# A change to a kernel

A Trainium2 kernel in Tile. Each change is traced through the code before it is run; then its result is given, and at the end why.

## The inputs

From the reference program:

~~~python
D_MODEL = 1024
BATCH = 1
SEQ = 512
DEPTH = 1
N_Q_HEADS = 16
N_KV_HEADS = 2
HEAD_DIM = 64
Q_PER_KV = N_Q_HEADS // N_KV_HEADS
WINDOW = 128
BLOCK = 128
ROPE_THETA = 500000.0
ROPE_DIM = HEAD_DIM // 4
ATTN_W = N_Q_HEADS * HEAD_DIM
KV_W = N_KV_HEADS * HEAD_DIM
CONV_CH = D_MODEL
CONV_WIDTH = 31
D_FF = 2816
PLE_DIM = 256
EPS = 1e-6
NEG_INF = -1e30
SPLIT_SIZES = (ATTN_W, KV_W, KV_W, 2 * CONV_CH, 2 * D_MODEL)
D_IN = sum(SPLIT_SIZES)
CHUNK = 64
MIX_WIDTH = D_MODEL
POOL_WIDTH = MIX_WIDTH // 2
POOL_WINDOWS = (2, 4, 8, 16)
POOL_GROUPS = len(POOL_WINDOWS)
POOL_GROUP_DIM = POOL_WIDTH // POOL_GROUPS
DN_WIDTH = MIX_WIDTH - POOL_WIDTH
DN_HEADS = 4
DN_HEAD_DIM = DN_WIDTH // DN_HEADS
CONV_K = 4
IN_COLS = POOL_WIDTH + 4 * DN_WIDTH + 2 * DN_HEADS
MEM_LEN = 256
XA_HEADS = 4
XA_HEAD_DIM = D_MODEL // XA_HEADS
D_FF_2 = 4 * D_MODEL
_drawn_inputs = setup_inputs
def setup_inputs(seed=0):
    out = dict(first_inputs(seed))
    for name, value in second_inputs(seed + 1).items():
        if name != "x":
            out[name + "_2"] = value
    return out
def setup_inputs(seed=0):
    import zlib
    import numpy as np
    out = dict(_drawn_inputs(seed))
    spreads = {}
    factors = {'q_norm': 8.0,
     'k_norm': 8.0,
     'sinks': 8.0,
     'dw_b': 4.417,
     'conv_ln_g': 2.899,
     'conv_ln_b': 8.0,
     'ffn2_norm': 2.922,
     'ple_gate_norm': 5.893,
     'a_log_2': 3.201,
     'dt_bias_2': 8.0,
     'dn_out_norm_g_2': 4.824,
     'norm_xattn_g_2': 8.0,
     'mem_norm_g_2': 8.0,
     'norm_mlp_g_2': 7.014}
    for name, (base, spread) in spreads.items():
        noise = np.random.default_rng([zlib.crc32(name.encode()), seed]).standard_normal(out[name].shape)
        drawn = base * np.exp(spread * noise) if base else spread * noise
        out[name] = __import__('jax').numpy.asarray(drawn.astype(out[name].dtype))
    for name, factor in factors.items():
        out[name] = (out[name] * factor).astype(out[name].dtype)
    return out
~~~

## The kernel

This version passes the check below. Parts that the changes do not touch are left out, as marked.

~~~python
import math
from contextlib import ExitStack
import numpy as np
import concourse.bass as bass
import concourse.tile as tile
from concourse import mybir
F32 = mybir.dt.float32
F32R = mybir.dt.float32r
AF = mybir.ActivationFunctionType
ALU = mybir.AluOpType
AX = mybir.AxisListType
P = 128
S = 512
D = 1024
ND = D // P
EPS = 1e-6
# ... lines 17 to 21 left out
    ("norm_mix_g_2", 8), ("pool_scale_2", 4), ("conv_w_2", 48), ("a_log_2", 16), ("dt_bias_2", 16),
    ("dn_out_norm_g_2", 1), ("norm_xattn_g_2", 8), ("mem_norm_g_2", 8), ("norm_mlp_g_2", 8),
    ("final_norm_g_2", 8),
]
VOFF, _o = {}, 0
for _n, _c in VEC_COLS:
    VOFF[_n] = _o
    _o += _c
NVEC = _o
CST_COLS = [
    ("ident", 128), ("ones", 128), ("bd64", 128), ("amask", 512), ("ropec", 512), ("ropes", 512),
    ("half", 2), ("triu", 128), ("gt", 128), ("cnt", 64), ("eps", 1),
]
COFF, _o = {}, 0
for _n, _c in CST_COLS:
# ... lines 37 to 42 stand in the diff
MIX_ORDER += [40, 41]
XA_ORDER = [("w_xk_2", m) for m in range(3)]
for _h in range(4):
    for _m in (2 * _h, 2 * _h + 1):
        XA_ORDER.append(("w_xq_2", _m))
        if 3 + _m < 8:
            XA_ORDER.append(("w_xk_2", 3 + _m))
    XA_ORDER += [("w_xv_2", 2 * _h), ("w_xv_2", 2 * _h + 1)]
def unit_plan():
    plan = []
    def add(name, ids, nb=8):
        for i in ids:
            plan.append((name, i, nb))
    def ffn(tag):
# ... lines 57 to 86 left out
class Kern:
    def __init__(self, ctx, tc, a, out, plan):
# ... lines 89 to 91 left out
        self.pc = pool("cst", bufs=1)
        self.pb = pool("big", bufs=1)
        self.pt = pool("tmp", bufs=1)
        self.pw = pool("wts", bufs=1)
        self.dr = pool("dram", bufs=1, space=bass.MemoryType.DRAM)
        self.ps = pool("psum", bufs=1, space=bass.MemoryType.PSUM)
# ... lines 98 to 100 left out
        self.bg = []
    def nm(self, s):
        self.n += 1
        return f"{s}_{self.n}"
    def big(self, s, dt=F32):
        return self.pb.tile([P, 8, S], dt, tag="b16", name=self.nm(s), bufs=5)
    def c5(self, s, bufs=10):
        return self.pm.tile([P, 542], F32, tag="c5", name=self.nm(s), bufs=bufs)
    def t2(self, s, dt=F32, cols=S, tag="t2", bufs=6):
        pool = self.pm if tag == "qs" else self.pt
        return pool.tile([P, cols], dt, tag=tag, name=self.nm(s), bufs=bufs)
    def mm(self):
        return self.ps.tile([P, S], F32, tag="mm", name=self.nm("mm"), bufs=self.MM)
    def pd(self):
        return self.pq.tile([P, S], F32, tag="pd", name=self.nm("pd"), bufs=self.PD)
    def phase(self, name, pd=4):
        ctx, self.PD = ExitStack(), pd
        self.pm = ctx.enter_context(self.tc.tile_pool(name=name, bufs=1))
        self.pq = ctx.enter_context(self.tc.tile_pool(name=name + "_ps", bufs=1, space=bass.MemoryType.PSUM))
        return ctx
    def sm(self):
        return self.ps.tile([P, S], F32, tag="sm", name=self.nm("sm"), bufs=4 - self.MM)
# ... lines 123 to 125 left out
    def ccol(self, name, lo=0, n=None):
        o = COFF[name] + lo
        n = n if n is not None else dict(CST_COLS)[name]
        return self.cst[:, o:o + n]
    AHEAD_DMA, AHEAD_SPLIT, BOOST, MM = 4, 2, 400, 3
    def w_dma(self, i, parts=1):
# ... lines 132 to 134 left out
        st = self.pw.tile([P, nb * P], F32, tag="wst", name=self.nm("wst"), bufs=2)
        self.staged[i] = st
        n = nb * P // parts
        for p in range(parts):
            self.nc.sync.dma_start(st[:, p * n:p * n + n], self.a[name][idx][:, p * n:p * n + n])
    def w_split(self, i, parts=1):
# ... lines 141 to 144 left out
        st = self.staged[i]
        h = self.pw.tile([P, nb * P], F32R, tag="wh", name=self.nm("wh"), bufs=3)
        l = self.pw.tile([P, nb * P], F32R, tag="wl", name=self.nm("wl"), bufs=3)
        self.split_[i] = (h, l)
        n = nb * P // parts
        for p in range(parts):
            c = slice(p * n, p * n + n)
            r = self.nc.scalar.copy(h[:, c], st[:, c])
            self.nc.vector.tensor_tensor(out=l[:, c], in0=st[:, c], in1=h[:, c].bitcast(F32), op=ALU.subtract)
# ... lines 154 to 159 left out
    def w_get(self, name, idx):
# ... lines 161 to 164 left out
        self.staged.pop(i)
        return self.split_.pop(i)
    def tick(self):
        live = []
        for g in self.bg:
            try:
                next(g)
                live.append(g)
            except StopIteration:
                pass
        self.bg = live
    def drain(self):
        while self.bg:
# ... lines 178 to 180 left out
    def mm3(self, ps, h, l, xh, xl, first, last):
        mm = self.nc.tensor.matmul
        self.last_mm = mm(ps, h, xh, start=first, stop=False)
        mm(ps, h, xl, start=False, stop=False)
        mm(ps, l, xh, start=False, stop=last)
    def unit(self, name, idx, xs, evac, N=S, fill=0, mid=None, ps=None):
        self.mark(f"{name}/{idx}")
        wh, wl = self.w_get(name, idx)
        ps = ps or self.mm()
        nb = len(xs)
        for k, (xh, xl) in enumerate(xs):
            sl = slice(k * P, k * P + P)
# ... lines 193 to 197 left out
        with self.tc.high_priority(offset=self.BOOST):
# ... lines 199 to 219 left out
        for wh, wl, ps, evac in begun:
# ... lines 221 to 233 left out
    def split(self, h, l, src, col=None):
        nc = self.nc
        if col is None:
            nc.scalar.copy(h, src)
            nc.vector.tensor_tensor(out=l, in0=src, in1=h.bitcast(F32), op=ALU.subtract)
        else:
            nc.scalar.activation(h, src, AF.Copy, scale=col)
            nc.vector.scalar_tensor_tensor(out=l, in0=src, scalar=col, in1=h.bitcast(F32),
                                           op0=ALU.mult, op1=ALU.subtract)
    def rsqrt(self, ps, n, out, N=S, after=None):
# ... lines 244 to 249 left out
        nc.scalar.activation(r0, lnv, AF.Exp, scale=-0.5)
# ... lines 251 to 253 left out
    def small(self, s, n=16):
        return self.pm.tile([P, n], F32, tag=s, name=self.nm(s))
    def rsqrt_small(self, v, out, tag, after=None):
        nc = self.nc
        n = v.shape[-1]
        lnv, r0 = (self.small(tag + k, n) for k in ("ln", "r0"))
        ln = nc.scalar.activation(lnv[:], v, AF.Ln)
        if after is not None:
            self.preload("natural_log_exp_and_others", after, ln)
        nc.scalar.activation(r0[:], lnv[:], AF.Exp, scale=-0.5)
        nc.vector.tensor_tensor(out=lnv[:], in0=r0[:], in1=r0[:], op=ALU.mult)
        nc.vector.scalar_tensor_tensor(out=lnv[:], in0=v, scalar=-0.5, in1=lnv[:], op0=ALU.mult, op1=ALU.mult)
        nc.vector.scalar_tensor_tensor(out=out, in0=lnv[:], scalar=1.5, in1=r0[:], op0=ALU.add, op1=ALU.mult)
    def preload(self, table, after, before):
        ld = self.nc.scalar.preload_act_table_set(table)
# ... lines 269 to 275 left out
    def feed(self, acc, x, last, N=S):
        nc = self.nc
        if not acc:
            pool = self.pt if acc is self.acc else self.pm
            acc.append(pool.tile([P, S], F32, tag="ss", name=self.nm("ss"))[:, :N])
# ... lines 281 to 283 left out
        self.last_sq = nc.scalar.square(sq, x)
# ... lines 285 to 287 left out
        ps = ps or self.sm()
        self.nc.tensor.matmul(ps[:, :N], self.ccol("ones"), acc[0], start=True, stop=True)
# ... lines 290 to 309 left out
    def lazy_R(self, acc, **k):
        st = []
# ... lines 312 to 316 left out
    def scaled(self, ps, R, tag="t2", bufs=6, N=S):
# ... lines 318 to 342 left out
    def ffn(self, tag, gnext, early=False):
        nc = self.nc
        ctx, held = self.phase(tag + "p"), []
        getR = self.lazy_R(self.acc)
        xs = self.xs()
        for lo, hi in ((0, 8), (8, 16), (16, 22)):
# ... lines 349 to 375 left out
            hs = [(hh[:, k, :], hl[:, k, :]) for k in range(n)]
# ... lines 377 to 393 left out
        ps = self.pd()
# ... lines 395 to 413 left out
    def q_chain(self, c, ps):
        nc = self.nc
        tt = nc.vector.tensor_tensor
# ... lines 417 to 420 left out
        tt(out=rot[:], in0=src[:], in1=self.rcg, op=ALU.mult)
        tt(out=sh[:], in0=sh[:], in1=self.rsg, op=ALU.mult)
        tt(out=rot[:], in0=rot[:], in1=sh[:], op=ALU.add)
        self.split(self.qh[:, c, :], self.ql[:, c, :], rot[:])
        yield
        ps = self.pd()
        sq = self.t2("sq")
        for n in range(4):
            blk = slice(n * P, n * P + P)
            nc.tensor.transpose(ps[:, blk], src[:, blk], self.ccol("ident"))
        self.last_sq = nc.scalar.square(sq[:], ps[:])
# ... lines 432 to 458 left out
        ps = self.pd()
        for b in range(4):
            nc.tensor.transpose(ps[:, b * P:(b + 1) * P], vT[:, b * P:(b + 1) * P], self.ccol("ident"))
# ... lines 462 to 465 left out
    def attn_a(self, grp, b):
# ... lines 467 to 471 left out
        st = self.pm.tile([P, 20], F32, tag="st", name=self.nm("st"), bufs=3)
        mx, nm, sm, es, rc = (st[:, 4 * i:4 * i + 4] for i in range(5))
        for hf in range(2):
            ps = self.pd()
            for par in range(2):
                qs = (slice(None), 2 * grp + hf, slice(b * P, b * P + P))
                kk = (slice(None), g, par, slice(k0, k0 + 256))
                self.mm3(ps[:, par * 256:par * 256 + 256], self.qh[qs], self.ql[qs],
                         self.kph[kk], self.kpl[kk], True, True)
            for par in range(2):
                j = 2 * hf + par
                nc.vector.tensor_tensor_reduce(
                    out=s[:, j, :], in0=ps[:, par * 256:par * 256 + 256], in1=mask, op0=ALU.add, op1=ALU.max,
                    scale=1.0, scalar=-3.0e38, accum_out=mx[:, j:j + 1])
# ... lines 486 to 490 left out
        for j in range(4):
            nc.scalar.activation(s[:, j, :], s[:, j, :], AF.Exp, bias=nm[:, j:j + 1],
                                 scale=qr[:, j:j + 1], accum_out=sm[:, j:j + 1])
# ... lines 494 to 510 left out
                nc.tensor.transpose(ps[:, j * P:j * P + P], s[:, j, kb * P:kb * P + P], self.ccol("ident"))
# ... lines 512 to 517 left out
        ps = self.sm()
# ... lines 519 to 527 left out
    def attention(self):
        steps = [(grp, b) for grp in range(4) for b in range(4)]
        live = []
        while steps or live:
# ... lines 532 to 537 left out
            live = [e for e in live if e[0] < 3]
# ... lines 539 to 584 left out
        ps = self.pd()
        nc.tensor.matmul(ps[:], self.ccol("ones"), self.s1[:], start=True, stop=True)
# ... lines 587 to 598 left out
        for _ in range(self.LN_WAIT):
            yield
        ps = self.pd()
        nc.tensor.matmul(ps[:], self.ccol("ones"), ss[:], start=True, stop=True)
# ... lines 603 to 620 left out
    def mix(self, gnext):
# ... lines 622 to 626 left out
        self.kph = self.pm.tile([P, 2, 2, S], F32R, tag="kph", name="kph")
        self.kpl = self.pm.tile([P, 2, 2, S], F32R, tag="kpl", name="kpl")
        self.vpad = self.pm.tile([P, 4, 2, 2, P], F32, tag="vpad", name="vpad")
        self.negs = self.small("negs")
# ... lines 631 to 633 left out
        run = lambda g: self.bg.append(g)
# ... lines 635 to 641 left out
        for c in range(ND):
            t = self.t2("tcb", tag="qs", bufs=4)
            def ev_cb(ps):
                z = ps if c else self.scaled(ps, getR())
                nc.scalar.activation(t[:], z[:], AF.Tanh, scale=0.5)
# ... lines 647 to 657 left out
        self.q2, self.q_r = self.small("q2", 64), {}
        self.bg.append(self.attention())
        tgd = self.dr.tile([P, 8, S], F32, tag="tgd", name="tgd")
        for i in MIX_ORDER:
            def ev_gb(ps):
                t = self.t2("gb")
                nc.scalar.activation(t[:], ps[:], AF.Tanh, scale=0.5)
# ... lines 665 to 669 left out
        for m in range(ND):
            self.unit("w_in", 26 + m, xn, lambda ps: nc.scalar.activation(a[:, m, :], ps[:], AF.Tanh, scale=0.5),
                      fill=F[3])
            if m == self.LN_AT:
                self.take((1000, 1000), None)
                self.bg.append(self.layer_norm())
# ... lines 676 to 683 left out
        def ev_c(m):
            def ev(ps):
                tg = self.t2("tg", tag="qs", bufs=4)
                nc.sync.dma_start(tg[:], tgd[:, m, :])
                nc.vector.scalar_tensor_tensor(out=tg[:], in0=tg[:], scalar=1.0, in1=ps[:],
                                               op0=ALU.add, op1=ALU.mult)
                nc.vector.tensor_tensor(out=tg[:], in0=tg[:], in1=a[:, m, :], op=ALU.add)
                self.split(mh[:, m, :], ml[:, m, :], tg[:])
# ... lines 692 to 701 left out
    def ple(self, gnext):
        nc = self.nc
        ctx = self.phase("plep")
        pr = self.pm.tile([P, 2, S], F32, tag="pr", name="pr")
        ph = self.pm.tile([P, 2, S], F32R, tag="ph", name="ph")
        pl = self.pm.tile([P, 2, S], F32R, tag="pl", name="pl")
        nc.sync.dma_start(pr[:], self.a["pT"])
        for k in range(2):
            self.split(ph[:, k, :], pl[:, k, :], pr[:, k, :])
        es, acc, getR = [], [], self.lazy_R(self.acc)
        for m in range(ND):
            def ev(ps):
                e = self.c5("e", 8)[:, :S]
                (nc.vector.tensor_copy if m > 4 else nc.scalar.copy)(e, ps[:])
                self.feed(acc, e, m == ND - 1)
                es.append(e)
            self.unit("ple_proj", m, [(ph[:, k, :], pl[:, k, :]) for k in range(2)], ev)
        getE, xs = self.lazy_R(acc, ps=self.pd()), self.xs()
# ... lines 720 to 735 left out
    def bc(self, col, n):
        return col.rearrange("p (a c) -> p a c", c=1).to_broadcast([P, n, P])
    def msk(self, name):
        return self.ccol(name).rearrange("p (a c) -> p a c", a=1).to_broadcast([P, 4, P])
    def dn(self, s):
        return self.pm.tile([P, 4, P], F32, tag=s, name=self.nm(s), bufs=4)
    def gates(self, bar):
        nc = self.nc
        v, tt = nc.vector, nc.vector.tensor_tensor
        yield
        yield
        ps = self.sm()
        for n in range(4):
            nc.tensor.transpose(ps[:, n * P:(n + 1) * P], bar[:, n * P:(n + 1) * P], self.ccol("ident"))
        pv = ps[:].rearrange("p (n c) -> p n c", n=4)
        v4 = lambda t: t[:].rearrange("p (n h) -> p n h", n=4)
        beta, y, w, e, s2, p = (self.small(k) for k in ("beta", "gy", "gw", "ge", "gs2", "gp"))
        v.tensor_scalar(out=v4(beta), in0=pv[:, :, 0:4], scalar1=-1.0, scalar2=80.0, op0=ALU.mult, op1=ALU.min)
        tt(out=v4(y), in0=pv[:, :, 32:36], in1=self.vcol("dt_bias_2", 0, 16).rearrange("p (n h) -> p n h", n=4),
           op=ALU.add)
        v.scalar_tensor_tensor(out=w[:], in0=y[:], scalar=-1.0, in1=y[:], op0=ALU.mult, op1=ALU.max)
        nc.scalar.activation(e[:], w[:], AF.Exp, scale=-1.0)
        nc.scalar.activation(beta[:], beta[:], AF.Exp)
# ... lines 759 to 762 left out
        tt(out=e[:], in0=e[:], in1=w[:], op=ALU.mult)
        tt(out=s2[:], in0=e[:], in1=e[:], op=ALU.mult)
# ... lines 765 to 770 left out
        nc.scalar.activation(e[:], self.vcol("a_log_2", 0, 16), AF.Exp)
        g = self.small("gg")
        v.scalar_tensor_tensor(out=g[:], in0=y[:], scalar=-1.0, in1=e[:], op0=ALU.mult, op1=ALU.mult)
        yield
        yield
        ps = self.sm()
        nc.tensor.matmul(ps[:, 0:16], self.ccol("triu"), g[:], start=True, stop=True)
        nc.tensor.matmul(ps[:, 16:32], self.ccol("gt"), g[:], start=True, stop=True)
        bg, kd = self.small("gbg"), self.small("gkd")
        nc.scalar.activation(bg[:], ps[:, 0:16], AF.Exp)
        nc.scalar.activation(kd[:], ps[:, 16:32], AF.Exp)
        tt(out=bg[:], in0=bg[:], in1=beta[:], op=ALU.mult)
        self.g_beta, self.g_g, self.g_bg, self.g_kd = beta, g, bg, kd
        self.g_last = self.small("glast")
    def conv4(self, raw, ch, out):
        nc = self.nc
        w = lambda j: self.vcol("conv_w_2", ch * 4 + j, 1)
        nc.scalar.activation(out, raw[:, 3:515], AF.Copy, scale=w(3))
# ... lines 789 to 795 stand in the diff
        sq = self.t2("sq")
        for n in range(4):
            blk = slice(n * P, n * P + P)
            nc.tensor.transpose(ps[:, blk], chunk[:, blk], self.ccol("ident"))
        for n in range(4):
# ... lines 801 to 822 stand in the diff
        kT = lambda h: self.kq[:, h, blk]
        qT = lambda h: self.kq[:, 4 + h, blk]
# ... lines 825 to 858 stand in the diff
        for h in range(4):
# ... lines 860 to 913 stand in the diff
                mm(packed(ps[:, h * H:h * H + H], l), A1[:, h, :], halves(U[:, h, :], l, 1), start=True, stop=True)
            if l < 6:
                nc.gpsimd.memset(A1[:], 0.0)
            u_odd = U[:].rearrange("p h (b two w) -> p (h b) two w", two=2, w=1 << l)[:, :, 1, :]
# ... lines 918 to 929 stand in the diff
            mm(ps[:, hs(h)], U[:, h, :], st["u"][:, h, :], start=True, stop=True)
        nc.scalar.copy(st["u"], r3(ps[:]))
        ps = self.pd()
        for h in range(4):
            mm(ps[:, hs(h)], st["w"][:, h, :], U[:, h, :], start=True, stop=True)
        nc.scalar.activation(st["w"], r3(ps[:]), AF.Copy, scale=-1.0)
        yield
        self.ready.add(n)
    def dn_scan(self, sts):
        nc = self.nc
        mm = nc.tensor.matmul
        r3 = lambda t: t.rearrange("p (h c) -> p h c", h=4)
        hs = lambda h: slice(h * P, h * P + P)
        St = self.pm.tile([P, 4, P], F32, tag="St", name="St")
        for n in range(4):
            while n not in self.ready:
                yield
            st = sts[n]
            u, w, at, kd = st["u"], st["w"], st["at"], st["kd"]
            qg = self.kq[:, 4:8, n * P:n * P + P]
            if n:
                ps = self.pd()
                for h in range(4):
                    mm(ps[:, hs(h)], w[:, h, :], St[:, h, :], start=True, stop=True)
                nc.vector.tensor_tensor(out=u, in0=r3(ps[:]), in1=u, op=ALU.add)
                yield
            if n < 3:
                ps = self.pd()
                for h in range(4):
                    mm(ps[:, hs(h)], kd[:, h, :], u[:, h, :], start=True, stop=True)
            po = self.pd()
            for h in range(4):
                if n:
                    mm(po[:, hs(h)], qg[:, h, :], St[:, h, :], start=True, stop=False)
                mm(po[:, hs(h)], at[:, h, :], u[:, h, :], start=n == 0, stop=True)
            if n == 0:
                nc.vector.tensor_copy(St[:], r3(ps[:]))
            elif n < 3:
                for h in range(4):
                    nc.vector.scalar_tensor_tensor(
                        out=St[:, h, :], in0=St[:, h, :], scalar=self.g_last[:, 4 * n + h:4 * n + h + 1],
                        in1=ps[:, hs(h)], op0=ALU.mult, op1=ALU.add)
            self.bg.append(self.dn_out(n, po))
            yield
    def dn_out(self, n, po):
        nc = self.nc
        hs = lambda h: slice(h * P, h * P + P)
        r3 = lambda t: t.rearrange("p (h c) -> p h c", h=4)
        rq = self.r_q[:, 4 * n:4 * n + 4]
        sc = self.pm.tile([P, 12], F32, tag="osc", name=self.nm("osc"), bufs=2)
        ss, v, r = (sc[:, 4 * i:4 * i + 4] for i in range(3))
        sq = self.t2("sq")
        for h in range(4):
            last = nc.scalar.activation(sq[:, hs(h)], po[:, hs(h)], AF.Square, accum_out=ss[:, h:h + 1])
        nc.vector.tensor_tensor(out=v, in0=ss, in1=rq, op=ALU.mult)
        nc.vector.tensor_tensor(out=v, in0=v, in1=rq, op=ALU.mult)
        nc.vector.tensor_scalar(out=v, in0=v, scalar1=1.0 / P, scalar2=EPS, op0=ALU.mult, op1=ALU.add)
        self.rsqrt_small(v, r, "o", last if n == 0 else None)
        nc.vector.tensor_tensor(out=r, in0=r, in1=rq, op=ALU.mult)
        o = self.t2("o")
        nc.vector.tensor_tensor(out=r3(o[:]), in0=r3(po[:]), in1=self.bc(r, 4), op=ALU.mult)
        yield
        yield
        ps = self.pd()
        for h in range(4):
            nc.tensor.transpose(ps[:, hs(h)], o[:, hs(h)], self.ccol("ident"))
        y = self.t2("y")
        blk = slice(n * P, n * P + P)
        nc.vector.tensor_tensor(out=r3(y[:]), in0=r3(ps[:]), in1=self.vz[:, 4:8, blk], op=ALU.mult)
        self.split(self.yd[:, 0:4, blk], self.yd[:, 4:8, blk], r3(y[:]))
    def pool_chunk(self, g, raw):
# ... lines 1001 to 1003 left out
        while sh < w:
# ... lines 1005 to 1009 left out
        t = self.t2("pp")
        ct = self.pm.tile([P, 16], F32, tag="pct", name=self.nm("pct"))
        nc.vector.tensor_tensor(out=ct[:], in0=cur[:, 16:32], in1=self.ccol("cnt", 16 * g, 16), op=ALU.mult)
        nc.vector.scalar_tensor_tensor(out=t[:], in0=cur[:, 16:528], scalar=1.0 / w, in1=raw[:, 16:528],
                                       op0=ALU.mult, op1=ALU.subtract)
        nc.vector.tensor_tensor(out=t[:, :16], in0=ct[:], in1=raw[:, 16:32], op=ALU.subtract)
        yield
        yield
        ps = self.pd()
        nc.tensor.matmul(ps[:], self.wpool[:, g * P:g * P + P], t[:], start=True, stop=True)
        self.split(self.yp[:, g, :], self.yp[:, 4 + g, :], ps[:], self.vcol("pool_scale_2", g))
    def mix2(self, gnext):
        nc = self.nc
        ctx = self.phase("mix2p")
# ... lines 1024 to 1035 stand in the diff
            nc.vector.tensor_tensor(out=t[:, pad:pad + S], in0=ps[:], in1=getR()[:], op=ALU.mult)
            return t
        self.yp = self.big("yp", F32R)
        def ev_u(g):
            return lambda ps: self.bg.append(self.pool_chunk(g, raw(ps, 16)))
        self.group([("w_in_2", 20, lambda ps: self.bg.append(self.gates(self.scaled(ps, getR())))),
                    ("w_in_2", 0, ev_u(0))], xs, 6)
        for g in range(1, 4):
            self.unit("w_in_2", g, xs, ev_u(g))
        for h in range(4):
            def ev_z(ps):
                z = self.vz[:, 4 + h, :]
                nc.vector.tensor_tensor(out=z, in0=ps[:], in1=getR()[:], op=ALU.mult)
                nc.scalar.activation(z, z, AF.Silu)
                nc.vector.tensor_scalar(out=z, in0=z, scalar1=self.vcol("dn_out_norm_g_2"), scalar2=None,
                                        op0=ALU.mult)
# ... lines 1052 to 1066 stand in the diff
                    c = dst[:, off + h, :]
# ... lines 1068 to 1077 stand in the diff
        ys = [(self.yp[:, k, :], self.yp[:, 4 + k, :]) for k in range(4)]
        for m in range(ND):
            while len(self.ready) < 2:
                self.tick()
            self.unit("w_out_20", m, ys, lambda ps: self.resid(m, ps, 1.0, None, False))
        self.drain()
        ys = [(self.yd[:, k, :], self.yd[:, 4 + k, :]) for k in range(4)]
        self.bg.append(self.mem_prep())
        for m in range(ND):
            self.unit("w_out_21", m, ys, lambda ps: self.resid(m, ps, 1.0, gnext, True))
        ctx.close()
    def alive(self, g):
        try:
            next(g)
            return True
        except StopIteration:
            return False
    def xhead(self, h):
        nc = self.nc
        qh, ql = (t[:, 2 * h:2 * h + 2, :] for t in (self.oh, self.ol))
        s = self.pm.tile([P, 4, 256], F32, tag="xs", name=self.nm("xs"), bufs=2)
        for hf in range(2):
            ps = self.pd()
            for i in range(2):
                bl = slice((2 * hf + i) * P, (2 * hf + i) * P + P)
                for d in range(2):
                    kk = 2 * h + d
                    self.mm3(ps[:, i * 256:i * 256 + 256], qh[:, d, bl], ql[:, d, bl],
                             self.xk[:, 0, kk, :], self.xk[:, 1, kk, :], d == 0, d == 1)
            st = self.pm.tile([P, 6], F32, tag="xst", name=self.nm("xst"), bufs=4)
            nm, sm, rc = (st[:, 2 * i:2 * i + 2] for i in range(3))
            p2 = ps[:].rearrange("p (a c) -> p a c", a=2)
            nc.vector.tensor_reduce(nm, p2, axis=AX.X, op=ALU.max, negate=True)
            nc.vector.tensor_scalar(out=nm, in0=nm, scalar1=1.0 / 16, scalar2=None, op0=ALU.mult)
            for i in range(2):
                nc.scalar.activation(s[:, 2 * hf + i, :], p2[:, i, :], AF.Exp, bias=nm[:, i:i + 1],
                                     scale=1.0 / 16, accum_out=sm[:, i:i + 1])
# ... lines 1115 to 1120 left out
        pth = self.pm.tile([P, 2, S], F32R, tag="pth", name=self.nm("pth"), bufs=1)
        ptl = self.pm.tile([P, 2, S], F32R, tag="ptl", name=self.nm("ptl"), bufs=1)
        for mb in range(2):
            ps = self.pd()
            for b in range(4):
                nc.tensor.transpose(ps[:, b * P:b * P + P], s[:, b, mb * P:mb * P + P], self.ccol("ident"))
            self.split(pth[:, mb, :], ptl[:, mb, :], ps[:])
        yield
        for d in range(2):
            ps = self.pd()
            cs = slice((2 * h + d) * P, (2 * h + d) * P + P)
# ... lines 1132 to 1134 left out
            self.split(self.oh[:, 2 * h + d, :], self.ol[:, 2 * h + d, :], ps[:])
    def mem_prep(self):
# ... lines 1137 to 1139 left out
        macc, raw = self.pm.tile([P, M], F32, tag="msum", name="msum"), []
        for i in range(4):
            raw.append(self.c5("memr", 4)[:, :S].rearrange("p (k t) -> p k t", k=2))
            nc.sync.dma_start(raw[i], self.a["memT"][:, 2 * i:2 * i + 2, :])
        for k in range(ND):
            with self.tc.high_priority(offset=self.BOOST):
                src = raw[k // 2][:, k % 2, :]
                sq = self.pm.tile([P, M], F32, tag="msq", name=self.nm("msq"))[:]
# ... lines 1148 to 1150 left out
                self.split(mem[:, 0, k, :], mem[:, 1, k, :], src, self.vcol("mem_norm_g_2", k))
# ... lines 1152 to 1154 left out
        for _ in range(0):
            yield
        self.mem = ops, self.norm_R([macc[:]], N=M, after=self.last_sq)
    last_mm = None
    mem = None
    def xa(self, gnext):
# ... lines 1161 to 1165 left out
        if self.mem is None:
            self.bg.append(self.mem_prep())
            self.drain()
        ms, RM = self.mem
        self.xk = self.pm.tile([P, 2, 8, M], F32R, tag="xk", name="xk")
        self.xv = self.pm.tile([P, 2, 2, D], F32R, tag="xv", name="xv")
        def v_tr(m, t):
            yield
            ps = self.pd()
            for mb in range(2):
                nc.tensor.transpose(ps[:, mb * P:mb * P + P], t[:, mb * P:mb * P + P], self.ccol("ident"))
            self.split(self.xv[:, 0, :, m * P:m * P + P], self.xv[:, 1, :, m * P:m * P + P],
# ... lines 1178 to 1180 left out
        for name, m in XA_ORDER:
            def ev_k(ps):
                t = self.scaled(ps, RM, N=M)
                self.split(self.xk[:, 0, m, :], self.xk[:, 1, m, :], t[:, :M])
            def ev_q(ps):
                t = self.scaled(ps, getR())
                self.split(self.oh[:, m, :], self.ol[:, m, :], t[:])
            def ev_v(ps):
                self.bg.append(v_tr(m, self.scaled(ps, RM, N=M)))
# ... lines 1190 to 1193 left out
            if name == "w_xv_2" and m % 2 == 0:
                self.bg.append(self.xhead(m // 2))
# ... lines 1196 to 1201 left out
    def mlp(self):
# ... lines 1203 to 1205 left out
        for s in range(4):
            hh, hl = self.big("hh", F32R), self.big("hl", F32R)
            for j in range(8):
                def ev(ps):
                    t = self.t2("t")
# ... lines 1211 to 1213 left out
                    self.split(hh[:, j, :], hl[:, j, :], t[:])
                self.unit("w_up_2", 8 * s + j, xs, ev)
            hs = [(hh[:, k, :], hl[:, k, :]) for k in range(8)]
            for m in range(ND - (s == 3)):
                self.unit(f"w_down_2{s}", m, hs, lambda ps: self.resid(m, ps, 1.0, None, s == 3))
                if s == 3:
                    x = self.x[:, m, :]
                    nc.scalar.activation(x, x, AF.Copy, scale=self.vcol("final_norm_g_2", m))
        self.final(hs)
    def final(self, hs):
        nc = self.nc
        self.mark("final/0")
        wh, wl = self.w_get("w_down_23", ND - 1)
        H = S // 2
        half = [slice(0, H), slice(H, S)]
        ps, rs = [self.mm()[:, :H] for _ in half], [self.sm()[:, :H], self.mm()[:, :H]]
        sqs = [self.t2("sq")[:, :H] for _ in half]
        def part(i, ks):
            for k in ks:
                sl = slice(k * P, k * P + P)
                self.mm3(ps[i], wh[:, sl], wl[:, sl], *(t[:, half[i]] for t in hs[k]), k == 0, k == ND - 1)
        def ones(i, src, **k):
            nc.tensor.matmul(rs[i], self.ccol("ones"), src, **k)
        def chunk(i):
            x = self.x[:, ND - 1, half[i]]
            nc.vector.tensor_tensor(out=x, in0=ps[i], in1=x, op=ALU.add)
            self.last_sq = nc.scalar.square(sqs[i], x)
            nc.gpsimd.tensor_scalar(out=x, in0=x, scalar1=self.vcol("final_norm_g_2", ND - 1), scalar2=None,
                                    op0=ALU.mult)
        def norm(i):
            ones(i, sqs[i], start=False, stop=True)
            R = self.t2("R", tag="R", bufs=2)[:, :H]
            self.rsqrt(rs[i], D, R, H, after=None if i else self.last_sq)
# ... lines 1247 to 1253 left out
        chunk(0)
        part(1, range(2))
        for i in range(2):
            ones(i, self.acc[0][:, half[i]], start=True, stop=False)
# ... lines 1258 to 1260 left out
        chunk(1)
# ... lines 1262 to 1286 left out
def tile_w(w, k0=0, k1=None):
    w = w[k0:k1]
    k, m = w.shape
    return np.ascontiguousarray(
        w.reshape(k // P, P, m // P, P).transpose(2, 1, 0, 3).reshape(m // P, P, k))
def cols(v):
    return np.asarray(v).reshape(-1, P).T
def constants():
    c = {}
    f = np.float32
    i = np.arange(P)
    c["ident"] = np.eye(P, dtype=f)
    c["ones"] = np.ones((P, P), f)
    c["bd64"] = (i[:, None] // 64 == i[None] // 64).astype(f)
    qi, kj = i[:, None], np.arange(256)[None]
    m0 = np.where(kj <= qi, 0.0, NEG)
    m1 = np.where((kj > qi) & (kj <= qi + 128), 0.0, NEG)
    c["amask"] = np.concatenate([m0, m1], 1).astype(f)
    inv = np.power(f(500000.0), -np.arange(0, 16, 2, dtype=f) / f(16)).astype(f)
    ang = (np.arange(S, dtype=f)[:, None] * inv[None]).astype(f)
    cos, sin = np.cos(ang).astype(f).T, np.sin(ang).astype(f).T
    rc, rs = np.ones((P, S), f), np.zeros((P, S), f)
    for h in (0, 64):
        rc[h:h + 8], rc[h + 8:h + 16] = cos, cos
        rs[h:h + 8], rs[h + 8:h + 16] = -sin, sin
    c["ropec"], c["ropes"] = rc, rs
    c["half"] = np.stack([i < 64, i >= 64], 1).astype(f)
# ... lines 1314 to 1324 stand in the diff
    c["eps"] = np.full((P, 1), EPS, f)
    return np.ascontiguousarray(np.concatenate([c[n] for n, _ in CST_COLS], 1).astype(f)), lvl
def layout(inp):
    g = {k: np.asarray(v) for k, v in inp.items()}
    a = {}
    a["xT"] = np.ascontiguousarray(g["x"][0].T.reshape(8, P, S).transpose(1, 0, 2))
    a["pT"] = np.ascontiguousarray(g["p"][0, 0].T.reshape(2, P, S).transpose(1, 0, 2))
    a["memT"] = np.ascontiguousarray(g["mem_2"][0].T.reshape(8, P, 256).transpose(1, 0, 2))
    for t in ("ffn1", "ffn2"):
        a[t + "_wgu"] = tile_w(g[t + "_wgu"][0])
        for s, (lo, hi) in enumerate(((0, 8), (8, 16), (16, 22))):
            a[f"{t}_wdown{s}"] = tile_w(g[t + "_wdown"][0], lo * P, hi * P)
    for n in ("w_in", "attn_proj", "conv_proj", "w_out", "ple_proj", "ple_gate_w", "w_xk_2", "w_xv_2",
              "w_xq_2", "w_xo_2", "w_up_2"):
        a[n] = tile_w(g[n][0])
    w = g["w_in_2"][0]
    pad = np.zeros((D, 21 * P), w.dtype)
# ... lines 1342 to 1349 left out
    a["w_pool_2"] = np.ascontiguousarray(g["w_pool_2"][0].transpose(1, 0, 2).reshape(P, 512))
# ... lines 1351 to 1356 left out
    for n in ("q_norm", "k_norm"):
        v[n] = np.concatenate([g[n][0], g[n][0]])[:, None]
    v["q_norm_r"] = v["q_norm"].reshape(2, 64)[:, [*range(8, 16), *range(8), *range(16, 64)]].reshape(P, 1)
    v["sinks"] = np.broadcast_to(g["sinks"][0], (P, 16))
    v["dw_w"] = g["dw_w"][0].reshape(31, 8, P).transpose(2, 1, 0).reshape(P, 248)
    v["conv_w_2"] = g["conv_w_2"][0].reshape(4, 12, P).transpose(2, 1, 0).reshape(P, 48)
    for n in ("a_log_2", "dt_bias_2"):
        v[n] = np.broadcast_to(np.tile(g[n][0], 4), (P, 16))
    a["vec"] = np.ascontiguousarray(np.concatenate([v[n] for n, _ in VEC_COLS], 1))
    a["cst"], a["lvl"] = constants()
    return a
def kernel(**inputs):
    import concourse.bacc as bacc
    from concourse.bass_utils import run_bass_kernel_spmd
# ... lines 1371 to 1378 left out
    got = np.asarray(r.results[0]["out"])
    return np.ascontiguousarray(got.transpose(2, 1, 0).reshape(1, S, D))
~~~

## The check

Each version is built for the chip and then run in the instruction-level simulator with its race detector on. The run must end, and the outputs must be finite and agree with the reference within bounds. A version can fail by a data race, a semaphore race, a deadlock, NaN or inf, wrong values, a read of memory that it has not written, or a refusal by the build. The simulator fills memory that was never written with NaN and refuses most reads of bytes that still belong to an earlier tile. Tile gives a tile its slot at its first write; tiles of one tag take their slots in the order in which the code first writes them, while other ready work may be reordered; a deadlock over slots is found when the kernel is built.

## Change 1, to the kernel above

~~~diff
--- before.py
+++ after.py
@@ -37,6 +37,7 @@
     COFF[_n] = _o
     _o += _c
 NCST = _o
+NLVL = 4 * P + 48
 MIX_ORDER = [0, 1]
 for _c in range(2, 8):
     MIX_ORDER += [32 + _c, _c]
@@ -789,7 +790,7 @@
         for j in range(3):
             nc.vector.scalar_tensor_tensor(out=out, in0=raw[:, j:j + S], scalar=w(j), in1=out,
                                            op0=ALU.mult, op1=ALU.add)
-    def token_squares(self, chunk, j):
+    def token_squares(self, chunk, j, keep=None):
         nc = self.nc
         yield
         ps = self.pd()
@@ -801,22 +802,77 @@
             blk = slice(n * P, n * P + P)
             self.last_sq = nc.scalar.activation(
                 sq[:, blk], ps[:, blk], AF.Square, accum_out=self.qk2[:, j + 4 * n:j + 4 * n + 1])
-    def dn_scales(self):
+        if keep is not None:
+            nc.scalar.copy(keep, ps[:].rearrange("p (n d) -> p n d", n=4))
+    def k_scales(self):
         tt = self.nc.vector.tensor_tensor
-        v, r = (self.pm.tile([P, 32], F32, tag=t, name=t) for t in ("qkv", "qkr"))
-        self.nc.vector.tensor_scalar(out=v[:], in0=self.qk2[:], scalar1=EPS, scalar2=None, op0=ALU.add)
-        self.rsqrt_small(v[:], r[:], "qk", self.last_sq)
-        self.r_k = r[:, 0:16]
-        self.r_q = self.small("rq")
-        self.nc.vector.tensor_scalar(out=self.r_q[:], in0=r[:, 16:32], scalar1=P ** -0.5, scalar2=None,
+        v, self.r_k = self.small("kv"), self.small("rk")
+        self.nc.vector.tensor_scalar(out=v[:], in0=self.qk2[:, 0:16], scalar1=EPS, scalar2=None, op0=ALU.add)
+        self.rsqrt_small(v[:], self.r_k[:], "kk", self.last_sq)
+        self.g_br = self.small("gbr")
+        tt(out=self.g_br[:], in0=self.g_beta[:], in1=self.r_k[:], op=ALU.mult)
+        tt(out=self.g_bg[:], in0=self.g_bg[:], in1=self.r_k[:], op=ALU.mult)
+        tt(out=self.g_kd[:], in0=self.g_kd[:], in1=self.r_k[:], op=ALU.mult)
+    def dq_scales(self):
+        v, self.r_q = self.small("qv2"), self.small("rq")
+        self.nc.vector.tensor_scalar(out=v[:], in0=self.qk2[:, 16:32], scalar1=EPS, scalar2=None, op0=ALU.add)
+        self.rsqrt_small(v[:], self.r_q[:], "qq", self.last_sq)
+        self.nc.vector.tensor_scalar(out=self.r_q[:], in0=self.r_q[:], scalar1=P ** -0.5, scalar2=None,
                                      op0=ALU.mult)
-        self.g_br = self.small("gbr")
-        tt(out=self.g_br[:], in0=self.g_beta[:], in1=self.r_k, op=ALU.mult)
-        tt(out=self.g_bg[:], in0=self.g_bg[:], in1=self.r_k, op=ALU.mult)
-        tt(out=self.g_kd[:], in0=self.g_kd[:], in1=self.r_k, op=ALU.mult)
+    def lcol(self, name, l=0):
+        o, n = {"lvl": (P * (l - 4), P), "bd16": (3 * P, P), "up32": (4 * P, 32), "d16": (4 * P + 32, 16)}[name]
+        return self.lvl[:, o:o + n]
+    def dn_tg(self, n):
+        tg = self.t2("tg")
+        for h in range(4):
+            self.nc.gpsimd.tensor_scalar(out=tg[:, h * P:h * P + P], in0=self.ccol("triu"),
+                                         scalar1=self.g_g[:, 4 * n + h:4 * n + h + 1], scalar2=None, op0=ALU.mult)
+        return tg
+    def dn_blocks(self):
+        nc = self.nc
+        v = nc.vector.tensor_tensor
+        u16 = self.pm.tile([P, 16, 16], F32, tag="u16", name="u16")
+        ex = lambda t: t.rearrange("p (a c) -> p a c", c=1).to_broadcast([P, 16, 16])
+        d16 = self.lcol("d16").rearrange("p (a c) -> p a c", a=1).to_broadcast([P, 16, 16])
+        nc.gpsimd.tensor_copy(u16[:], d16)
+        sel = []
+        for q in range(4):
+            sel.append(self.pm.tile([P, 4, P], F32R, tag="A1", name=self.nm("sel"), bufs=4))
+            nc.gpsimd.tensor_tensor(
+                out=sel[q][:], in0=self.lcol("bd16").rearrange("p (a c) -> p a c", a=1).to_broadcast([P, 4, P]),
+                in1=self.bc(self.lcol("d16")[:, 4 * q:4 * q + 4], 4), op=ALU.mult)
+        while self.fronts < 4:
+            yield
+        g16 = self.pm.tile([P, 16, 16], F32, tag="g16", name="g16")
+        v(out=g16[:], in0=ex(self.g_br[:]), in1=d16, op=ALU.mult)
+        yield
+        ps = self.pd()
+        nc.tensor.matmul(ps[:, :256], self.lcol("bd16"), g16[:].rearrange("p a c -> p (a c)"), start=True, stop=True)
+        v(out=g16[:], in0=ps[:, :256].rearrange("p (a c) -> p a c", c=16), in1=self.ld[:], op=ALU.mult)
+        self.split(self.ldh[:], self.ldl[:], g16[:])
+        yield
+        for js in ((0, 1), (2, 3), (4, 5, 6), (7, 8, 9, 10, 11), (12, 13, 14)):
+            ps, o = self.pd(), 0
+            reps = []
+            for j in js:
+                w = 15 - j
+                r = ps[:, o:o + 16 * w].rearrange("p (a c) -> p a c", c=w)
+                sj = sel[j // 4][:, j % 4, :]
+                nc.tensor.matmul(r, sj, self.ldh[:, :, j + 1:], start=True, stop=False)
+                nc.tensor.matmul(r, sj, self.ldl[:, :, j + 1:], start=False, stop=True)
+                reps.append((j, w, r))
+                o += 16 * w
+            for j, w, r in reps:
+                t = self.pm.tile([P, 16, 15], F32, tag="t16", name=self.nm("t16"))
+                v(out=t[:, :, :w], in0=r, in1=u16[:, :, j:j + 1].to_broadcast([P, 16, w]), op=ALU.mult)
+                v(out=u16[:, :, j + 1:], in0=u16[:, :, j + 1:], in1=t[:, :, :w], op=ALU.add)
+            if js[0] in (4, 12):
+                yield
+        self.u16 = u16
     def dn_chunk(self, n, st):
         nc = self.nc
         tt = nc.vector.tensor_tensor
+        gt_ = nc.gpsimd.tensor_tensor
         mm, tr = nc.tensor.matmul, nc.tensor.transpose
         ones, ident = self.ccol("ones"), self.ccol("ident")
         blk = slice(n * P, n * P + P)
@@ -825,34 +881,44 @@
         r3 = lambda t: t.rearrange("p (h c) -> p h c", h=4)
         hs = lambda h: slice(h * P, h * P + P)
         gcol = slice(4 * n, 4 * n + 4)
-        lvl = lambda l: self.lvl[:, l * P:l * P + P]
+        lvl = lambda l: self.lcol("lvl", l)
         col = lambda t, h: t[:, 4 * n + h:4 * n + h + 1]
         stt = nc.vector.scalar_tensor_tensor
-        tg = self.t2("tg")
-        for h in range(4):
-            nc.gpsimd.tensor_scalar(out=tg[:, hs(h)], in0=self.ccol("triu"),
-                                    scalar1=col(self.g_g, h), scalar2=None, op0=ALU.mult)
+        tg = self.dn_tg(n)
         yield
         ps = self.pd()
         mm(ps[:], self.ccol("gt"), tg[:], start=True, stop=True)
         em = self.t2("em")
         nc.scalar.activation(em[:], ps[:], AF.Exp)
         at = st["at"] = self.dn("at")
-        nc.gpsimd.tensor_tensor(out=at[:], in0=r3(em[:]), in1=self.msk("triu"), op=ALU.mult)
-        ps = self.pd()
-        mm(ps[:], ones, tg[:], start=True, stop=True)
-        eg = self.t2("eg")
-        nc.scalar.activation(eg[:], ps[:], AF.Exp)
-        nc.vector.tensor_copy(self.g_last[:, gcol], r3(eg[:])[:, :, 127])
-        yield
-        lt, U, A1 = (self.dn(k) for k in ("lt", "U", "A1"))
-        T = self.pm.tile([P, 4, P // 2], F32, tag="T", name=self.nm("T"), bufs=4)
+        gt_(out=at[:], in0=r3(em[:]), in1=self.msk("triu"), op=ALU.mult)
+        yield
+        while not self.k_ready:
+            yield
+        lt = self.dn("lt")
         ps = self.pd()
         for h in range(4):
             mm(ps[:, hs(h)], kT(h), kT(h), start=True, stop=True)
         for h in range(4):
             stt(out=lt[:, h, :], in0=ps[:, hs(h)], scalar=col(self.r_k, h), in1=em[:, hs(h)],
                 op0=ALU.mult, op1=ALU.mult)
+        lx = self.pm.tile([P, 4, 32], F32, tag="lx", name=self.nm("lx"))
+        for q in range(4):
+            p = slice(32 * q, 32 * q + 32)
+            gt_(out=lx[p], in0=lt[p, :, p],
+                in1=self.lcol("up32")[p].rearrange("p (a c) -> p a c", a=1).to_broadcast([32, 4, 32]), op=ALU.mult)
+        gt_(out=self.ld[:, gcol, :], in0=lx[:, :, :16], in1=lx[:, :, 16:], op=ALU.add)
+        self.fronts += 1
+        yield
+        while not self.q_ready:
+            yield
+        tg = self.dn_tg(n)
+        yield
+        ps = self.pd()
+        mm(ps[:], ones, tg[:], start=True, stop=True)
+        eg = self.t2("eg")
+        nc.scalar.activation(eg[:], ps[:], AF.Exp)
+        nc.vector.tensor_copy(self.g_last[:, gcol], r3(eg[:])[:, :, 127])
         ps = self.pd()
         for h in range(4):
             mm(ps[:, hs(h)], kT(h), qT(h), start=True, stop=True)
@@ -860,54 +926,43 @@
             stt(out=at[:, h, :], in0=ps[:, hs(h)], scalar=col(self.r_k, h), in1=at[:, h, :],
                 op0=ALU.mult, op1=ALU.mult)
         qg = self.kq[:, 4:8, blk]
-        tt(out=qg, in0=qg, in1=r3(eg[:]), op=ALU.mult)
-        yield
+        gt_(out=qg, in0=qg, in1=r3(eg[:]), op=ALU.mult)
+        yield
+        while self.u16 is None:
+            yield
+        for _ in range(n):
+            yield
         H = P // 2
+        U, A1 = self.dn("U"), self.dn("A1")
+        T = self.pm.tile([P, 4, P // 2], F32, tag="T", name=self.nm("T"), bufs=4)
         def halves(t, l, odd):
             w = 1 << l
             return t.rearrange("p (b two w) -> p b two w", two=2, w=w)[:, :, odd, :]
         def packed(t, l):
             return t.rearrange("p (b w) -> p b w", w=1 << l)
-        def a1_evac(ps, l):
+        def turn(l):
+            ps = self.pd()
+            for h in range(4):
+                tr(ps[:, hs(h)], U[:, h, :], ident)
+            nc.scalar.copy(packed(T[:].rearrange("p h c -> p (h c)"), l), halves(ps[:], l, 0))
+        gt_(out=U[:].rearrange("p h (b r) -> p h b r", r=16),
+            in0=self.u16[:, gcol, :].rearrange("p h (a r) -> p h a r", a=1).to_broadcast([P, 4, 8, 16]),
+            in1=self.lcol("bd16").rearrange("p (a b r) -> p a b r", a=1, r=16).to_broadcast([P, 4, 8, 16]),
+            op=ALU.mult)
+        nc.gpsimd.memset(A1[:], 0.0)
+        st["kd"], st["w"] = self.ktok[:, n], self.kq[:, 0:4, blk]
+        gt_(out=st["w"], in0=st["kd"], in1=self.bc(self.g_bg[:, gcol], 4), op=ALU.mult)
+        yield
+        turn(4)
+        gt_(out=st["kd"], in0=st["kd"], in1=self.bc(self.g_kd[:, gcol], 4), op=ALU.mult)
+        yield
+        for l in range(4, 7):
+            ps = self.pd()
+            for h in range(4):
+                mm(ps[:, h * H:h * H + H], lt[:, h, :], T[:, h, :], start=True, stop=True)
             for h in range(4):
                 stt(out=halves(A1[:, h, :], l, 0), in0=packed(ps[:, h * H:h * H + H], l), scalar=col(self.g_br, h),
                     in1=halves(lvl(l), l, 0), op0=ALU.mult, op1=ALU.mult)
-        ps = self.pd()
-        for h in range(4):
-            tr(ps[:, hs(h)], lt[:, h, :], ident)
-        for h in range(4):
-            stt(out=A1[:, h, :], in0=ps[:, hs(h)], scalar=col(self.g_br, h), in1=lvl(0), op0=ALU.mult, op1=ALU.mult)
-        tt_ = nc.gpsimd.tensor_tensor
-        for h in range(4):
-            tt_(out=packed(T[:, h, :], 1), in0=halves(A1[:, h, :], 1, 0), in1=halves(ident, 1, 0), op=ALU.add)
-        yield
-        ps = self.pd()
-        for h in range(4):
-            tr(ps[:, hs(h)], A1[:, h, :], ident)
-        nc.gpsimd.memset(A1[:], 0.0)
-        tt(out=U[:], in0=r3(ps[:]), in1=self.msk("ident"), op=ALU.add)
-        yield
-        def keys():
-            ps = self.pd()
-            for h in range(4):
-                tr(ps[:, hs(h)], kT(h), ident)
-            st["kd"], st["w"] = self.dn("kd"), self.kq[:, 0:4, blk]
-            for h in range(4):
-                nc.scalar.activation(st["w"][:, h, :], ps[:, hs(h)], AF.Copy, scale=col(self.g_bg, h))
-            for h in range(4):
-                nc.scalar.activation(st["kd"][:, h, :], ps[:, hs(h)], AF.Copy, scale=col(self.g_kd, h))
-        def values():
-            ps = self.pd()
-            for h in range(4):
-                tr(ps[:, hs(h)], self.vz[:, h, blk], ident)
-            st["u"] = self.vz[:, 0:4, blk]
-            for h in range(4):
-                nc.scalar.activation(st["u"][:, h, :], ps[:, hs(h)], AF.Copy, scale=col(self.g_beta, h))
-        for l in range(1, 7):
-            ps = self.pd()
-            for h in range(4):
-                mm(ps[:, h * H:h * H + H], lt[:, h, :], T[:, h, :], start=True, stop=True)
-            a1_evac(ps, l)
             yield
             ps = self.pd()
             for h in range(4):
@@ -918,12 +973,14 @@
             tt(out=u_odd, in0=packed(ps[:, :4 * H], l), in1=u_odd, op=ALU.add)
             yield
             if l < 6:
-                ps = self.pd()
-                for h in range(4):
-                    tr(ps[:, hs(h)], U[:, h, :], ident)
-                nc.scalar.copy(packed(T[:].rearrange("p h c -> p (h c)"), l + 1), halves(ps[:], l + 1, 0))
-                if l in (3, 4):
-                    (keys if l == 3 else values)()
+                turn(l + 1)
+                if l == 4:
+                    ps = self.pd()
+                    for h in range(4):
+                        tr(ps[:, hs(h)], self.vz[:, h, blk], ident)
+                    st["u"] = self.vz[:, 0:4, blk]
+                    for h in range(4):
+                        nc.scalar.activation(st["u"][:, h, :], ps[:, hs(h)], AF.Copy, scale=col(self.g_beta, h))
                 yield
         ps = self.pd()
         for h in range(4):
@@ -1024,12 +1081,16 @@
         self.spill_x()
         getR = self.lazy_R(self.acc)
         xs = self.xs()
-        self.lvl = self.pm.tile([P, 7 * P], F32, tag="lvl", name="lvl")
+        self.lvl = self.pm.tile([P, NLVL], F32, tag="lvl", name="lvl")
         nc.sync.dma_start(self.lvl[:], self.a["lvl"])
         self.wpool = self.t2("wpool", tag="R", bufs=2)
         nc.sync.dma_start(self.wpool[:], self.a["w_pool_2"])
         self.kq, self.vz = self.big("kq"), self.big("vz")
         self.ready = set()
+        self.ktok = self.pm.tile([P, 4, 4, P], F32, tag="ktok", name="ktok")
+        self.ld = self.pm.tile([P, 16, 16], F32, tag="ld", name="ld")
+        self.ldh, self.ldl = (self.pm.tile([P, 16, 16], F32R, tag=t, name=t) for t in ("ldh", "ldl"))
+        self.fronts, self.k_ready, self.q_ready, self.u16 = 0, False, False, None
         def raw(ps, pad):
             t = self.c5("raw", 4)
             nc.gpsimd.memset(t[:, :pad], 0.0)
@@ -1052,15 +1113,14 @@
             self.unit("w_in_2", 16 + h, xs, ev_z)
         self.qk2 = self.small("qk2", 32)
         sts = [{} for _ in range(4)]
-        chunks = [self.dn_chunk(n, sts[n]) for n in range(4)]
-        def staggered():
-            self.dn_scales()
-            live = []
-            while chunks or live:
-                if chunks:
-                    live.append(chunks.pop(0))
-                live = [g for g in live if self.alive(g)]
-                yield
+        def scales(keys):
+            yield
+            if keys:
+                self.k_scales()
+                self.k_ready = True
+            else:
+                self.dq_scales()
+                self.q_ready = True
         for base, ch0, dst, off in ((8, 4, self.kq, 0), (4, 0, self.kq, 4), (12, 8, self.vz, 0)):
             for h in range(4):
                 def ev(ps):
@@ -1068,10 +1128,14 @@
                     self.conv4(raw(ps, 3), ch0 + h, c)
                     nc.scalar.activation(c, c, AF.Silu)
                     if dst is self.kq:
-                        self.bg.append(self.token_squares(c, h + 4 * off))
+                        self.bg.append(self.token_squares(c, h + 4 * off, self.ktok[:, :, h, :] if off == 0 else None))
+                        if h == 3:
+                            self.bg.append(scales(off == 0))
                 self.unit("w_in_2", base + h, xs, ev)
-            if off == 4:
-                self.bg.append(staggered())
+                if off == 0 and h in (1, 2):
+                    self.bg += [self.dn_chunk(n, sts[n]) for n in (2 * h - 2, 2 * h - 1)]
+                if off == 0 and h == 3:
+                    self.bg.append(self.dn_blocks())
         self.yd = self.big("yd", F32R)
         self.bg.append(self.dn_scan(sts))
         self.reload_x()
@@ -1314,11 +1378,16 @@
     c["triu"] = (i[:, None] <= i[None]).astype(f)
     c["gt"] = (i[:, None] > i[None]).astype(f)
     lv = []
-    for l in range(7):
+    for l in range(4, 7):
         s = 1 << l
         j, r = i[:, None], i[None]
         lv.append(-((j // (2 * s) == r // (2 * s)) & (r % (2 * s) < s) & (j % (2 * s) >= s)).astype(f))
-    lvl = np.ascontiguousarray(np.concatenate(lv, 1))
+    j, r = i[:, None], i[None]
+    bd16 = (j // 16 == r // 16).astype(f)
+    t = np.arange(32)[None]
+    up32 = -((j % 32 // 16 == t // 16) & (t % 16 > j % 16)).astype(f)
+    d16 = (j % 16 == np.arange(16)[None]).astype(f)
+    lvl = np.ascontiguousarray(np.concatenate(lv + [bd16, up32, d16], 1))
     t = np.arange(16)
     c["cnt"] = np.concatenate(
         [np.broadcast_to((f(1.0) / np.minimum(t + 1, w).astype(f)), (P, 16)) for w in (2, 4, 8, 16)], 1)
~~~

### Trace

1. Hunks in order.
   - `NLVL` = 560.
   - `token_squares` gains `keep`, a ScalarE copy of the transposed chunk out of its pd bank.
   - `dn_scales` becomes `k_scales` and `dq_scales`.
   - New: `lcol`, `dn_tg` (tag t2) and `dn_blocks` (tags u16, g16, t16, and `sel` in tag A1).
   - `dn_chunk` splits into a front (tg, em, at, lt, lx, ld), a q part and a level loop from 4 to 6. `keys` is replaced by products on `ktok`.
   - `mix2` allocates ktok, ld, ldh, ldl and the flags. Its loops queue `scales`, the chunks and `dn_blocks`.
   - `constants` keeps levels 4 to 6 and adds bd16, up32 and d16.

2. Table layout. The host concatenates 3·128 + 128 + 32 + 16 = 560 columns, equal to `NLVL`. `lcol("lvl", 4)` starts at 0 and level 6 at 256; bd16 is at 384, up32 at 512, d16 at 544 to 560. The offsets agree with the concatenation order.

3. Does the 16-block inverse compute the same U?
   - `lt[j, r]` is k·k times r_k[j] times decay, with source j on partitions. The removed code transposed it, scaled by `g_br` at r and masked with a negative sign, then transposed back.
   - In `lx`, quadrant q takes columns 32q to 32q+31 times up32, which is -1 where t is in j's half and t%16 > j%16. Adding the two 16-wide halves leaves the one nonzero half, so ld holds the strict upper block with a minus sign.
   - em off the triangle is exp(0) = 1, so the zeros of the mask multiply finite numbers.
   - The bd16 matmul of `g_br * d16` gives, at column c, br of token c in the row's block. That is the missing factor, applied before the split into ldh and ldl.
   - `sel[j // 4][:, j % 4, :]` is (k//16 == m//16)(k%16 == j), so r is row j of the block's N. Then `u16[:, :, j+1:] += u16[:, :, j] * N[j, j+1:]` for j = 0..14 builds (I-N)^-1.
   - First trip, j = 0: w = 15, with u column 0 equal to e_0. Middle, j = 7: w = 8, after columns 0 to 6 have been added. Last, j = 14: w = 1, column 15 only. U's diagonal blocks match.

4. PSUM widths in `dn_blocks`: 16·(15+14) = 464, 16·25 = 400, 16·30 = 480, 16·30 = 480, 16·6 = 96, all at most 512 fp32 in one bank. Each pair (start, then stop) finishes before the next starts in that bank. The Trainium skill's PSUM page says `first_mm` clears bits and not data, so finished sums survive.

5. Levels. `turn(4)` packs the even 16-halves of U^T: b = 16, w = 16 gives 256 columns, T's size. The removed code did the same with `l + 1`. A1 is cleared by `nc.gpsimd.memset(A1[:], 0.0)` before its first stt and again while l < 6. U is written wholly by the broadcast product before its transpose.

6. Operand legality. GpSimd touches only SBUF: em, lt, ktok, eg, u16, lvl; every PSUM read is ScalarE or VectorE. The U product needs at most three free dims (h, b, r). The lx slices start at 0, 32, 64 and 96 for both inputs, so the quadrants match. The new matmuls have both operands F32R, or both F32 for bd16 with g16. F32R with odd inner runs (15, 13, 1) is new; the Trainium skill does not state a rule against it, so it stays a small open risk.

7. Slots of tag A1. `sel` writes all four first; the chunks' A1 tiles come after `self.u16 = u16`, hence after the last matmul on sel[3] in code order. Each release is therefore traced before the next claim, and no cycle forms.

8. Slots of t2 (6). Each chunk's em now lives from its second step until `k_ready`: 4 held. The remaining two serve sq of `token_squares` and the tg of later chunks, each consumed without waiting for k_scales. In the q part four tg are held across one yield plus one eg, 5 in all; the ems went at the lt stage. No seventh live tile appears. ld, u16 and g16 are single tiles; lx and t16 are reused only after their readers.

9. Generator order for keys. `scales` yields once and sits behind the h = 3 `token_squares`, which also yields once, so on the second tick the squares are traced and then `k_scales`. Chunks queued earlier spin on `k_ready`, and `fronts` reaches 4 one tick later. `g_beta`, `g_bg` and `g_g` come from `gates`, queued some nine units before the first chunk. Its printed yields are four; lines 759 to 770 are partly left out.

10. ktok and kq. `keep` for all four h is traced before `k_ready`; the reads come after u16. `st["w"]` overwrites `kq[:, 0:4, blk]` after the chunk's own kT matmuls. The old copies scaled k by `g_bg` and by `g_kd`; the new products do the same, w before kd is rescaled in place. qg is rescaled after the q·k matmul and after the q squares.

11. Does the values transpose run before v exists? The removed schedule reached `values()` 17 ticks after the q loop. Now, from the q h = 3 evacuation: tick 2 sets `q_ready`, 3 tg, 4 eg, 5 U, 6 turn, 7 and 8 level 4, 9 the read of `self.vz[:, h, blk]`. The four v units must have evacuated by then. At one tick per unit that is tick 4, and at two it is tick 8. Above two, chunk 0 would read unwritten vz.

12. Continuing step 11: `unit`'s tick lines are left out, so the count stays open.

13. Space. ktok's 8192 bytes replace the four kd tiles (8192). The new 16x16 tiles and lx add about 6.5 KiB and lvl drops 1344 bytes. The total cannot be formed.

14. Weighing. The algebra, offsets, bank widths, slots and generator order all close. The riskiest access is the vz transpose, now 9 ticks after q; it is covered by the v units' ticks if a unit ticks at most twice, which is not printed. The odd F32R widths and the space total are lesser risks. The forecast is a pass.

Verdict before the run: it passes the check (chance of passing: 70 in 100).

### Result

The version deadlocked.

~~~text
DeadlockException: Deadlock detected!
Tile u16_10757 (needed by I-10758, InstTensorCopy from kernel.py::837) is waiting for a slot of tag 'u16' (without tag= or offset=, a tile's tag is its name) of pool 'mix2p' (bufs=1); all of that tag's slots are held by u16_10086.
Tile sel_1764_10763 (needed by I-10764, InstTensorTensor from kernel.py::841) is waiting for a slot of tag 'A1' of pool 'mix2p' (bufs=4); all of that tag's slots are held by A1_1734_10663, A1_1748_10708, sel_1762_10759, sel_1763_10761.
Tile U_1809_10984 (needed by I-10987, InstTensorTensor from kernel.py::948) is waiting for a slot of tag 'U' of pool 'mix2p' (bufs=4); all of that tag's slots are held by U_1733_10662, U_1747_10707, U_1768_10786, U_1783_10862.
Tile wh_1928_11705 (needed by I-11707, InstTensorCopy from kernel.py::153) is waiting for a slot of tag 'wh' of pool 'wts' (bufs=3); all of that tag's slots are held by wh_1710_10539, wh_1729_10648, wh_1909_11596.
Tile lt_1750_10713 (needed by I-10719, InstTensorScalarPtr from kernel.py::903) is waiting for a slot of tag 'lt' of pool 'mix2p' (bufs=4); all of that tag's slots are held by lt_1640_10135, lt_1643_10151, lt_1646_10167, lt_1649_10183.
Tile wst_1930_11709 (needed by I-11710, InstDMACopy from kernel.py::140) is waiting for a slot of tag 'wst' of pool 'wts' (bufs=2); all of that tag's slots are held by wst_1731_10652, wst_1911_11600.
Tile pd_1779_10834 (needed by I-10835, InstMatmult from kernel.py::850) is waiting for a slot of tag 'pd' of pool 'mix2p_ps' (bufs=4); all of that tag's slots are held by pd_1751_10714, pd_1754_10730, pd_1774_10803, pd_1777_10819.
If the tiles on a line above must be live at the same time, raise bufs= for their tag or give some of them another tag.
  line 1445, in kernel: with tile.TileContext(nc) as tc:
~~~

## Trying a fix

The message shows a second `u16` and a second run of `sel` tiles, a fifth `U` and a fifth `lt`, although `mix2` is meant to start `dn_blocks` once and four chunks. The loop tuples are `(8, 4, self.kq, 0)`, `(4, 0, self.kq, 4)` and `(12, 8, self.vz, 0)`: `off` is 0 for the keys and for the values. The added tests `if off == 0 and h in (1, 2)` and `if off == 0 and h == 3` therefore queue all five generators again during the value units. The second set asks for slots that the first still holds; the `wh`, `wst` and `pd` lines are likely its consequence. A repair must make both tests true for the keys alone. `base == 8` does so; the `off == 0` uses inside `ev` are already under `if dst is self.kq`.

~~~diff
--- before.py
+++ after.py
@@ -1133,7 +1133,7 @@
                             self.bg.append(scales(off == 0))
                 self.unit("w_in_2", base + h, xs, ev)
-                if off == 0 and h in (1, 2):
+                if base == 8 and h in (1, 2):
                     self.bg += [self.dn_chunk(n, sts[n]) for n in (2 * h - 2, 2 * h - 1)]
-                if off == 0 and h == 3:
+                if base == 8 and h == 3:
                     self.bg.append(self.dn_blocks())
         self.yd = self.big("yd", F32R)
~~~

With both tests true only for the keys, `u16` is claimed once, `U` and `lt` four times each, and the four `sel` tiles precede the four chunk `A1` tiles, so the reported claims all fit. The numbering suggests the second `dn_blocks` began about when chunk 1 claimed `U`, hence the value units end before chunk 0 reads `vz`. Unseen risks are the space total, the odd-width F32R matmuls, and the GpSimd products on 32-partition slices. A pass is likelier than not. Chance of passing: 80 in 100.

The patched version was refused by the build.

~~~text
DOES NOT COMPILE: (Matmult: I-10305)Source Kernel "kernel:"File "kernel.py",line 861 [INTERNAL_ERROR] [NCC_IXCG864] ISA check failed
 6# 0x00005626E988859B in bin/walrus_driver
[cut]
~~~

### A second try, on top of the first

The first fault is gone: the deadlock no longer shows, and another that it hid now does. Counted from line 850 of the first message, the bd16 matmul, line 861 is the `start=True` matmul of `sj` with `self.ldh[:, :, j + 1:]` in `dn_blocks`. The code generator refuses it; the rest of the message is cut and names no rule. What sets this matmul apart from the other printed F32R ones is the moving operand: innermost runs of 15 - j elements, from column j + 1 of each 16. For j = 0 that is 15, an odd run at an odd column. Likely that is refused. A repair needs even, aligned runs in both matmuls. Taking all 256 contiguous columns gives the width `xhead` already uses; VectorE can take the slice from PSUM instead.

~~~diff
--- before.py
+++ after.py
@@ -852,15 +852,15 @@
         self.split(self.ldh[:], self.ldl[:], g16[:])
         yield
-        for js in ((0, 1), (2, 3), (4, 5, 6), (7, 8, 9, 10, 11), (12, 13, 14)):
+        for js in ((0, 1), (2, 3), (4, 5), (6, 7), (8, 9), (10, 11), (12, 13), (14,)):
             ps, o = self.pd(), 0
             reps = []
             for j in js:
                 w = 15 - j
-                r = ps[:, o:o + 16 * w].rearrange("p (a c) -> p a c", c=w)
+                r = ps[:, o:o + 256]
                 sj = sel[j // 4][:, j % 4, :]
-                nc.tensor.matmul(r, sj, self.ldh[:, :, j + 1:], start=True, stop=False)
-                nc.tensor.matmul(r, sj, self.ldl[:, :, j + 1:], start=False, stop=True)
-                reps.append((j, w, r))
-                o += 16 * w
+                nc.tensor.matmul(r, sj, self.ldh[:].rearrange("p a c -> p (a c)"), start=True, stop=False)
+                nc.tensor.matmul(r, sj, self.ldl[:].rearrange("p a c -> p (a c)"), start=False, stop=True)
+                reps.append((j, w, r.rearrange("p (a c) -> p a c", c=16)[:, :, j + 1:]))
+                o += 256
             for j, w, r in reps:
                 t = self.pm.tile([P, 16, 15], F32, tag="t16", name=self.nm("t16"))
~~~

Each product now has 256 contiguous columns in and out, and two fill the 512 of a bank, so fifteen need eight groups. VectorE still reads only columns j + 1 onward, so the recurrence is unchanged. Yields still follow the groups beginning at 4 and 12, and j = 14 comes before `self.u16` is set, so the `A1` order holds. The pd tiles are read within their own step. The unnamed ISA rule and the later simulation remain the risks. Chance of passing: 82 in 100.

The patched version passed the check.

The run confirms the two patches together; no run tested the second with the first taken out, and the patched version was not run on a chip. They cure both faults. The second gives up the narrowing products: each matmul covers 256 columns where 16·(15 - j) are used, in eight bank groups instead of five. The moving operand was not all that the second patch changed: the output `r` also went from 16·(15 - j) to 256 contiguous columns. No run separates the odd count, the odd starting column and the shape of the output.

## Why change 1 failed

The rule is that tiles of one tag share its `bufs` slots, so a generator queued once too often can ask for slots that the first set still holds; where those slots come free only behind the claim, the build deadlocks. It comes from the pools and the check. Before the change, `if off == 4:` was true in one pass, and `staggered` drew on one list of four chunks.

The second `dn_blocks` did not wait at `while self.fronts < 4`, because `fronts` had reached 4 with the first set.

The second fault is a refusal by the code generator's ISA check of an F32R matmul. The message names no rule. The runs bear out this much: the `start=True` matmul was refused for at least one j while it had moving runs of 15 - j elements and an output of 16·(15 - j) columns, and it passed with 256 contiguous columns in both. That an odd run or an odd start is what the check rejects is likely. The removed level code used F32 tiles, and the printed F32R matmuls took whole blocks, so the case had not arisen.

On a chip. The build stops while the instructions are being ordered, so no program exists and nothing reaches a chip.

The trace in hindsight. Step 9 followed the queueing only in the key pass, and no step ran the outer loop's third trip. Steps 7 and 8 then assumed four chunks and one block solver. Putting the `off` of the printed `(12, 8, self.vz, 0)` into `if off == 0 and h in (1, 2)` gives true and shows the second set.

Step 7's "no cycle forms" is false for the version as changed: the second set's `sel` tiles claim A1 slots while first-set chunks are still taking theirs. Step 8's claim that `u16` is a single tile is false too: the first message shows a second one waiting for its slot. Step 14's claim that the slots and the generator order "all close" is false for the same reason.

The widths in step 4 recount correctly, but they bound only the bank. Step 6 named the odd F32R runs and step 14 called them a lesser risk; the second run refused the first matmul of that loop. Step 11's early read of `vz` stayed open in the trace; the patched version passed with those ticks unchanged.

To carry over. When a change moves work into a loop over tuples behind a test on one field, evaluate the test for every tuple and count how often each generator is queued, then compare the tiles with `bufs`. Where it also brings an operand shape that no passing matmul has, treat that shape as a separate risk of refusal by the build.
